# mLSTM chunk matmuls: unpadded queries, 64-row operands per head, new PSUM placement, and float32r causal mask and identity

A Trainium2 kernel in raw Bass, reviewed for correctness before it was run.

## The reference

~~~python
import jax, jax.numpy as jnp
from jax import lax
import numpy as np
D_MODEL = 1024
BATCH = 1
SEQ = 1024
DEPTH = 1
ATTN_HEADS = 16
ATTN_KV_HEADS = 4
ATTN_HEAD_DIM = 64
ATTN_GROUPS = ATTN_HEADS // ATTN_KV_HEADS
ATTN_WIDTH = ATTN_HEADS * ATTN_HEAD_DIM
ATTN_KV_WIDTH = ATTN_KV_HEADS * ATTN_HEAD_DIM
WINDOW = 128
ATTN_BLOCK = 128
MLSTM_HEADS = 8
MLSTM_QK_DIM = 64
MLSTM_V_DIM = 128
MLSTM_QK_WIDTH = MLSTM_HEADS * MLSTM_QK_DIM
MLSTM_V_WIDTH = MLSTM_HEADS * MLSTM_V_DIM
MLSTM_CHUNK = 64
CONV_WIDTH = 4
FORGET_BIAS_LO = 3.0
FORGET_BIAS_HI = 6.0
M_INIT = -1e30
RMS_EPS = 1e-6
SPLIT_SIZES = (ATTN_WIDTH, ATTN_KV_WIDTH, ATTN_KV_WIDTH, ATTN_WIDTH,
               MLSTM_QK_WIDTH, MLSTM_QK_WIDTH, MLSTM_V_WIDTH, MLSTM_HEADS, MLSTM_HEADS,
               MLSTM_V_WIDTH, MLSTM_V_WIDTH, D_MODEL, D_MODEL)
SPLIT_IDX = tuple(sum(SPLIT_SIZES[:i + 1]) for i in range(len(SPLIT_SIZES) - 1))
PROJ_WIDTH = sum(SPLIT_SIZES)
F_GATE_OFFSET = sum(SPLIT_SIZES[:8])
kernel_name = 'hybrid_swa_sink_mlstm_gated_merge'
def rms_norm(x, w):
    xf = x.astype(jnp.float32)
    y = xf * lax.rsqrt(jnp.mean(xf * xf, axis=-1, keepdims=True) + RMS_EPS)
    return (y * w.astype(jnp.float32)).astype(x.dtype)
def head_rms_norm(h, w):
    y = h * lax.rsqrt(jnp.mean(h * h, axis=-1, keepdims=True) + RMS_EPS)
    return y * w.astype(jnp.float32).reshape(MLSTM_HEADS, MLSTM_V_DIM)
def sliding_window_sink_attention(q, k, v, sinks):
    B, T = q.shape[0], q.shape[1]
    nb = T // ATTN_BLOCK
    qb = q.reshape(B, nb, ATTN_BLOCK, ATTN_KV_HEADS, ATTN_GROUPS, ATTN_HEAD_DIM)
    kb = k.reshape(B, nb, ATTN_BLOCK, ATTN_KV_HEADS, ATTN_HEAD_DIM)
    vb = v.reshape(B, nb, ATTN_BLOCK, ATTN_KV_HEADS, ATTN_HEAD_DIM)
    def with_prev(t):
        prev = jnp.concatenate([jnp.zeros_like(t[:, :1]), t[:, :-1]], axis=1)
        return jnp.concatenate([prev, t], axis=2)
    kw, vw = with_prev(kb), with_prev(vb)
    scores = jnp.einsum('bnqkgd,bnskd->bnkgqs', qb, kw).astype(jnp.float32) * (ATTN_HEAD_DIM ** -0.5)
    blk = jnp.arange(nb)[:, None] * ATTN_BLOCK
    q_pos = blk + jnp.arange(ATTN_BLOCK)[None, :]
    k_pos = blk - ATTN_BLOCK + jnp.arange(2 * ATTN_BLOCK)[None, :]
    rel = q_pos[:, :, None] - k_pos[:, None, :]
    allowed = (rel >= 0) & (rel < WINDOW) & (k_pos[:, None, :] >= 0)
    scores = jnp.where(allowed[None, :, None, None], scores, -jnp.inf)
    sink = sinks.astype(jnp.float32).reshape(ATTN_KV_HEADS, ATTN_GROUPS)[None, None, :, :, None, None]
    sink = jnp.broadcast_to(sink, scores.shape[:-1] + (1,))
    probs = jax.nn.softmax(jnp.concatenate([scores, sink], axis=-1), axis=-1)[..., :-1]
    out = jnp.einsum('bnkgqs,bnskd->bnqkgd', probs.astype(v.dtype), vw)
    return out.reshape(B, T, ATTN_WIDTH)
def causal_depthwise_conv(u, w, b):
    out = lax.conv_general_dilated(u, w[:, None, :], window_strides=(1,),
                                   padding=[(CONV_WIDTH - 1, 0)],
                                   dimension_numbers=('NWC', 'WIO', 'NWC'),
                                   feature_group_count=u.shape[-1])
    return out + b
def mlstm_chunkwise(q, k, v, i_pre, f_pre):
    B, T, H, dk = q.shape
    dv = v.shape[-1]
    nc = T // MLSTM_CHUNK
    def chunked(t):
        return jnp.moveaxis(t.reshape((B, nc, MLSTM_CHUNK) + t.shape[2:]), 3, 1)
    q = chunked(q) * (dk ** -0.5)
    k = chunked(k)
    v = chunked(v)
    ig = chunked(i_pre)
    logf = jax.nn.log_sigmoid(chunked(f_pre))
    b = jnp.cumsum(logf, axis=-1)
    causal = jnp.tril(jnp.ones((MLSTM_CHUNK, MLSTM_CHUNK), dtype=bool))
    log_d = jnp.where(causal, b[..., :, None] - b[..., None, :] + ig[..., None, :], -jnp.inf)
    g = b[..., -1]
    a = g[..., None] - b + ig
    m_loc = jnp.max(a, axis=-1)
    wts = jnp.exp(a - m_loc[..., None])
    c_loc = jnp.einsum('bhcl,bhclv,bhclk->bhcvk', wts, v, k)
    n_loc = jnp.einsum('bhcl,bhclk->bhck', wts, k)
    def step(carry, inp):
        c, n, m = carry
        g_c, m_l, c_l, n_l = inp
        m_new = jnp.maximum(g_c + m, m_l)
        s_prev = jnp.exp(g_c + m - m_new)
        s_loc = jnp.exp(m_l - m_new)
        c_new = s_prev[..., None, None] * c + s_loc[..., None, None] * c_l
        n_new = s_prev[..., None] * n + s_loc[..., None] * n_l
        return (c_new, n_new, m_new), (c, n, m)
    init = (jnp.zeros((B, H, dv, dk), q.dtype), jnp.zeros((B, H, dk), q.dtype),
            jnp.full((B, H), M_INIT, q.dtype))
    xs = (jnp.moveaxis(g, 2, 0), jnp.moveaxis(m_loc, 2, 0),
          jnp.moveaxis(c_loc, 2, 0), jnp.moveaxis(n_loc, 2, 0))
    _, (c_prev, n_prev, m_prev) = lax.scan(step, init, xs)
    c_prev = jnp.moveaxis(c_prev, 0, 2)
    n_prev = jnp.moveaxis(n_prev, 0, 2)
    m_prev = jnp.moveaxis(m_prev, 0, 2)
    m_inter = b + m_prev[..., None]
    m_row = jnp.maximum(m_inter, jnp.max(log_d, axis=-1))
    s = jnp.einsum('bhclk,bhcsk->bhcls', q, k) * jnp.exp(log_d - m_row[..., None])
    inter = jnp.exp(m_inter - m_row)
    num = jnp.einsum('bhcls,bhcsv->bhclv', s, v) + inter[..., None] * jnp.einsum('bhcvk,bhclk->bhclv', c_prev, q)
    den = jnp.sum(s, axis=-1) + inter * jnp.einsum('bhck,bhclk->bhcl', n_prev, q)
    h = num / jnp.maximum(jnp.abs(den), jnp.exp(-m_row))[..., None]
    return jnp.moveaxis(h, 1, 3).reshape(B, T, H, dv)
def hybrid_layer(x, norm_w, w_in, b_in, attn_sinks, conv_w, conv_b, mlstm_norm_w,
                 w_branch_attn, w_branch_mlstm, w_out):
    B, T, _ = x.shape
    f32 = jnp.float32
    h = rms_norm(x, norm_w)
    proj = jnp.einsum('btd,de->bte', h, w_in) + b_in
    (a_q, a_k, a_v, a_z, m_q, m_k, m_v, m_i, m_f, m_o, m_z,
     g_attn, g_mlstm) = jnp.split(proj, SPLIT_IDX, axis=-1)
    attn = sliding_window_sink_attention(a_q.reshape(B, T, ATTN_HEADS, ATTN_HEAD_DIM),
                                         a_k.reshape(B, T, ATTN_KV_HEADS, ATTN_HEAD_DIM),
                                         a_v.reshape(B, T, ATTN_KV_HEADS, ATTN_HEAD_DIM),
                                         attn_sinks)
    branch_a = jnp.einsum('bte,ed->btd', attn * jax.nn.silu(a_z), w_branch_attn)
    qk = jax.nn.silu(causal_depthwise_conv(jnp.concatenate([m_q, m_k], axis=-1), conv_w, conv_b))
    mq, mk = jnp.split(qk, 2, axis=-1)
    h_tilde = mlstm_chunkwise(mq.reshape(B, T, MLSTM_HEADS, MLSTM_QK_DIM).astype(f32),
                              mk.reshape(B, T, MLSTM_HEADS, MLSTM_QK_DIM).astype(f32),
                              m_v.reshape(B, T, MLSTM_HEADS, MLSTM_V_DIM).astype(f32),
                              m_i.astype(f32), m_f.astype(f32))
    h_m = head_rms_norm(h_tilde, mlstm_norm_w).reshape(B, T, MLSTM_V_WIDTH).astype(x.dtype)
    h_m = jax.nn.sigmoid(m_o) * h_m * jax.nn.silu(m_z)
    branch_m = jnp.einsum('bte,ed->btd', h_m, w_branch_mlstm)
    merged = jax.nn.sigmoid(g_attn) * branch_a + jax.nn.sigmoid(g_mlstm) * branch_m
    return x + jnp.einsum('btd,de->bte', merged, w_out)
def setup_inputs(seed: int = 0) -> dict:
    key = jax.random.key(seed)
    ks = jax.random.split(key, 12)
    nrm = jax.random.normal
    x = nrm(ks[0], (BATCH, SEQ, D_MODEL), jnp.float32)
    norm_w = 1.0 + 0.02 * nrm(ks[1], (DEPTH, D_MODEL), jnp.float32)
    w_in = nrm(ks[2], (DEPTH, D_MODEL, PROJ_WIDTH), jnp.float32) * (D_MODEL ** -0.5)
    b_in = 0.01 * nrm(ks[3], (DEPTH, PROJ_WIDTH), jnp.float32)
    b_in = b_in.at[:, F_GATE_OFFSET:F_GATE_OFFSET + MLSTM_HEADS].add(
        jnp.linspace(FORGET_BIAS_LO, FORGET_BIAS_HI, MLSTM_HEADS, dtype=jnp.float32))
    attn_sinks = 0.5 * nrm(ks[4], (DEPTH, ATTN_HEADS), jnp.float32)
    conv_w = nrm(ks[5], (DEPTH, CONV_WIDTH, 2 * MLSTM_QK_WIDTH), jnp.float32) * (CONV_WIDTH ** -0.5)
    conv_b = 0.01 * nrm(ks[6], (DEPTH, 2 * MLSTM_QK_WIDTH), jnp.float32)
    mlstm_norm_w = 1.0 + 0.02 * nrm(ks[7], (DEPTH, MLSTM_V_WIDTH), jnp.float32)
    w_branch_attn = nrm(ks[8], (DEPTH, ATTN_WIDTH, D_MODEL), jnp.float32) * (ATTN_WIDTH ** -0.5)
    w_branch_mlstm = nrm(ks[9], (DEPTH, MLSTM_V_WIDTH, D_MODEL), jnp.float32) * (MLSTM_V_WIDTH ** -0.5)
    w_out = nrm(ks[10], (DEPTH, D_MODEL, D_MODEL), jnp.float32) * (D_MODEL ** -0.5)
    final_norm_w = 1.0 + 0.02 * nrm(ks[11], (D_MODEL,), jnp.float32)
    return {'x': x, 'norm_w': norm_w, 'w_in': w_in, 'b_in': b_in, 'attn_sinks': attn_sinks,
            'conv_w': conv_w, 'conv_b': conv_b, 'mlstm_norm_w': mlstm_norm_w,
            'w_branch_attn': w_branch_attn, 'w_branch_mlstm': w_branch_mlstm,
            'w_out': w_out, 'final_norm_w': final_norm_w}
def reference(x, norm_w, w_in, b_in, attn_sinks, conv_w, conv_b, mlstm_norm_w,
              w_branch_attn, w_branch_mlstm, w_out, final_norm_w):
    for layer in range(DEPTH):
        x = hybrid_layer(x, norm_w[layer], w_in[layer], b_in[layer], attn_sinks[layer],
                         conv_w[layer], conv_b[layer], mlstm_norm_w[layer],
                         w_branch_attn[layer], w_branch_mlstm[layer], w_out[layer])
    return rms_norm(x, final_norm_w)
_drawn_inputs = setup_inputs
def setup_inputs(seed=0):
    import zlib
    import numpy as np
    out = dict(_drawn_inputs(seed))
    spreads = {}
    factors = {'norm_w': 6.757,
     'attn_sinks': 200.0,
     'conv_b': 64.0,
     'mlstm_norm_w': 110.849,
     'final_norm_w': 22.621}
    for name, (base, spread) in spreads.items():
        noise = np.random.default_rng([zlib.crc32(name.encode()), seed]).standard_normal(out[name].shape)
        drawn = base * np.exp(spread * noise) if base else spread * noise
        out[name] = __import__('jax').numpy.asarray(drawn.astype(out[name].dtype))
    for name, factor in factors.items():
        out[name] = (out[name] * factor).astype(out[name].dtype)
    return out
~~~

## The kernel before

This version passed the check below.

Parts that the change does not touch are left out, as marked.

~~~python
import concourse.bass as bass
from concourse import mybir
from contextlib import ExitStack
F32 = mybir.dt.float32
F32R = mybir.dt.float32r
BF16 = mybir.dt.bfloat16
I8 = mybir.dt.int8
ALU = mybir.AluOpType
ACT = mybir.ActivationFunctionType
AXX = mybir.AxisListType.X
ds = bass.ds
P = 128
D = 1024
T = 1024
KT = D // P
NB = T // P
HEADS, KV, HD = 16, 4, 64
GR = HEADS // KV
MH, MK, MV = 8, 64, 128
PAIRS = MH // 2
EPS = 1e-6
NEG = -1e30
BANK = 512
Q0, K0, V0, Z0 = 0, 1024, 1280, 1536
MQ0, MK0, MV0, MI0, MF0, MO0, MZ0, GA0, GM0 = 2560, 3072, 3584, 4608, 4616, 4624, 5648, 6672, 7696
R_Q, R_K, R_V, R_Z, R_MQ, R_MK, R_MV, R_O, R_MZ, R_GA, R_GM = 0, 8, 10, 12, 20, 24, 28, 36, 44, 52, 60
R_NORM, R_MNORM, R_CONVW, R_CONVB, ROWS = 68, 76, 84, 116, 124
S1, S2, S3, S4, S5 = 0, 5, 29, 37, 77
S6 = 85
GATES = 1
TERMS = 3
MMS = 2 * KT * TERMS
COPIED = 5
# ... lines 34 to 44 left out
        body(i)
def build(nc, x, norm_w, w_in, b_in, sinks, conv_w, conv_b, mnorm_w, wba, wbm, w_out, fnorm_w, out):
    ctx = ExitStack()
    with ctx:
        def sb(name, shape, dt=F32, stack=None):
            return (stack or ctx).enter_context(nc.sbuf_tensor(name, shape, dt))
        def sem(name):
            return ctx.enter_context(nc.semaphore(name))
        hT_hi = sb("hT_hi", [P, KT, T], F32R)
        hT_lo = sb("hT_lo", [P, KT, T], F32R)
        w_raw = sb("w_raw", [P, 2, KT, P])
        w_hi = [sb(f"w_hi{s}", [P, KT, P], F32R) for s in range(2)]
        w_lo = [sb(f"w_lo{s}", [P, KT, P], F32R) for s in range(2)]
        ev = [sb(f"ev{s}", [P, T]) for s in range(2)]
        ident = sb("ident", [P, P])
        ident_b = sb("ident_b", [P, P], BF16)
        par = sb("par", [P, ROWS])
        par_half = sb("par_half", [P, ROWS])
        from_prev = sb("from_prev", [P, P], I8)
        cur_T = sb("cur_T", [P, P])
        prev_T = sb("prev_T", [P, P])
        causal = sb("causal", [P, P], BF16)
        ones_r = sb("ones_r", [40, P], F32R)
        head_col = sb("head_col", [40, MH])
        pair_mask = sb("pair_mask", [MH, PAIRS, NB])
        decay_rows = sb("decay_rows", [MH, PAIRS, NB])
        decay_tab = sb("decay_tab", [P, PAIRS, NB])
        gate_bias = sb("gate_bias", [40, 1])
        sink_tab = sb("sink_tab", [P, HEADS])
        zero_col = sb("zero_col", [P, 1])
        neg_col = sb("neg_col", [P, 1])
        sumsq = sb("sumsq", [P, 2 * NB])
        rstd = sb("rstd", [P, 2 * NB])
        m_before = sb("m_before", [MH, NB])
        decay = sb("decay", [MH, NB])
        row_max = sb("row_max", [P, GR])
        neg_max = sb("neg_max", [P, GR])
# ... lines 82 to 96 left out
        (gate_T, c_split), (th0,) = aliased([
            [("gate_T", [P, NB, 4, MH]), ("c_split", [40, T])],
            [("th0", [P, T])]])
        ctx.enter_context(nc.sbuf_tensor("hold_gates", [P, 5, 2 * P], F32))
        (xs,), gt, (U,), (wo_hi,) = aliased([
            [("xs", [P, NB, T])],
            [(f"gt{i}", [P, T]) for i in range(7)] + [("gt_r", [P, T], F32R)],
            [("U", [P, KT, T])],
            [("wo_hi", [P, KT, T], F32R)]])
        ctx.enter_context(nc.sbuf_tensor("hold_u", [P, KT, T], F32))
        att, (u_hi, u_lo), ml, (merged, wo_lo, th1), (_, wo_raw) = aliased([
            [("k_dup", [P, KV, T]), ("v_tok", [P, NB, KV * HD]), ("k_hi", [P, T], F32R), ("k_lo", [P, T], F32R), ("v_head", [P, NB, HD]),
             ("q_split", [P, GR, T], F32R), ("silu_z", [P, 2, T]),
             ("probs0", [P, GR, P]), ("probs1", [P, GR, P]), ("pT_cur", [P, GR, P]), ("pT_prev", [P, GR, P])],
            [("u_hi", [P, KT, T], F32R), ("u_lo", [P, KT, T], F32R)],
            [("raw_q", [P, T + 3]), ("raw_k", [P, T + 3]), ("mq_pad", [P, 2, T]), ("mk_T", [P, T]),
             ("v1", [P, NB, 2, MV + 1]), ("h_tok", [P, NB, 2, MV + 1]), ("gates", [P, 2, T]), ("z_buf", [P, T]),
             ("tanh_buf", [P, T]), ("dmat", [P, 2, P]), ("s_T", [P, 2, P]), ("inter", [P, 2, MV + 1]),
             ("k_w", [P, 2, MK]), ("state", [P, MV + 1]), ("c_heads", [40, 2, T], F32R), ("junk", [P, MV])],
            [("merged", [P, KT, T]), ("wo_lo", [P, KT, T], F32R), ("th1", [P, T])],
            [("under_merged", [P, KT, T]), ("wo_raw", [P, KT, T])]])
        k_dup, v_tok, k_hi, k_lo, v_head, q_split, silu_z, probs0, probs1, pT_cur, pT_prev = att
        probs = [probs0, probs1]
        param_rows = pT_prev[:, 0, :]
        ones8 = pT_cur[0:MH, 0, :]
        parity_sel = pT_cur[0:MH, 1, :]
        (raw_q, raw_k, mq_pad, mk_T, v1, h_tok, gates, z_buf, tanh_buf, dmat, s_T, inter, k_w, state,
         c_heads, junk) = ml
        g_i, g_f, g_t1, g_t2, g_t3, g_t4, g_t5 = gt[:7]
        c_hi = gt[7]
        ps = ctx.enter_context(nc.psum_tensor("ps", [P, 8, BANK], F32))
        BANKS = [[0, 2, 4, 5, 6, 7, 1, 3], [4, 5, 1, 3, 6, 7, 4, 5]]
        FRESH = 6
        X = [4, 5, 6, 7]
        def dense_ps(t):
            return ps[:, 2 * slot(t):2 * slot(t) + 2, :].rearrange("p b n -> p (b n)")
        scr_a = nc.dram_tensor("branch_a_scratch", [KT, P, T], F32).ap()
        scr_g = nc.dram_tensor("tanh_gm_scratch", [KT, P, T], F32).ap()
        params_in = sem("params_in")
        bias_in = sem("bias_in")
        x_in = [sem(f"x_in{t}") for t in range(NB)]
        gate_slot_clear = sem("gate_slot_clear")
        w_in_sem = [sem(f"w_landed{s}") for s in range(2)]
        w_split = sem("w_split")
        tile_done = sem("tile_done")
        tile_out = sem("tile_out")
        consts_made = sem("consts_made")
        params_T = sem("params_T")
        params_ready = sem("params_ready")
        x_sumsq = sem("x_sumsq")
# ... lines 147 to 242 left out
        def _(sp):
            for t in range(4):
                sp.dma_start(xs[:, t, :], x_rows[:, t, :]).then_inc(x_in[t], 16)
            for row, src in ((R_Q, b_in[0:MI0]), (R_O, b_in[MO0:GM0 + D]), (R_NORM, norm_w),
                             (R_MNORM, mnorm_w), (R_CONVB, conv_b)):
                rows = src.shape[0] // P
                sp.dma_start(param_rows[row:row + rows, :], src.rearrange("(r n) -> r n", n=P)).then_inc(params_in, 16)
            sp.dma_start(param_rows[R_CONVW:R_CONVW + 32, :],
                          conv_w.rearrange("j (r n) -> (j r) n", n=P)).then_inc(params_in, 16)
# ... lines 252 to 283 left out
            def branch_m_step(i):
# ... lines 285 to 292 left out
                for j in range(2):
                    if later(i):
                        sp.wait_ge(wo_split, used[j])
                    sp.wait_ge(gm_out[j], stored)
                    sp.dma_start(th_gm[j][:], scr_g[ds(rows[j], 1)].rearrange("a p n -> p (a n)")).then_inc(th_in[j], 16)
                    row = ds(rows[j], 1)
                    sp.dma_start(merged[:, row, :], scr_a[row].rearrange("a p n -> p a n")).then_inc(merged_in[j], 16)
# ... lines 300 to 330 left out
            for s in range(2):
# ... lines 332 to 334 left out
                sp.wait_ge(branch_a_out[s], 16 * (KT // 2))
        @block.gpsimd
        def _(pool):
            gate_raw = w_raw[:, slot(GATES), :, 0:P // 2]
            nc.gpsimd.memset(sumsq[:], 0.0)
            nc.gpsimd.memset(gate_raw, 0.0).then_inc(gate_slot_clear, 1)
            def triangle(dst, inside, outside, base, free_step, chan):
                nc.gpsimd.memset(dst, inside)
                pool.drain()
                nc.gpsimd.affine_select(out=dst, in_=dst, compare_op=ALU.is_ge, fill=outside, base=base,
                                        pattern=[[free_step, P]], channel_multiplier=chan)
            nc.gpsimd.memset(ident[:], 0.0)
            nc.gpsimd.memset(zero_col[:], 0.0)
            nc.gpsimd.memset(neg_col[:], NEG)
            pool.drain()
            nc.gpsimd.affine_select(out=ident[:], in_=ident[:], compare_op=ALU.not_equal, fill=1.0, base=0,
                                    pattern=[[-1, P]], channel_multiplier=1)
            triangle(from_prev[:], 1.0, 0.0, -1, 1, -1)
            triangle(cur_T[:], 1.0, 0.0, 0, 1, -1)
            triangle(prev_T[:], 1.0, 0.0, -1, -1, 1)
            triangle(causal[:], 0.0, NEG, 0, 1, -1)
            nc.gpsimd.tensor_copy(ident_b[:], ident[:])
            nc.gpsimd.memset(ones_r[:].bitcast(F32), 1.0)
            nc.gpsimd.memset(ones8, 1.0)
            nc.gpsimd.memset(head_col[:], 0.0)
            nc.gpsimd.memset(parity_sel, 0.0)
            nc.gpsimd.memset(pair_mask[:], 1.0)
            pool.drain()
            for first in (0, 32):
                nc.gpsimd.affine_select(out=head_col[:], in_=head_col[:], compare_op=ALU.not_equal, fill=1.0,
                                        base=-first, pattern=[[-1, MH]], channel_multiplier=1)
                pool.drain()
            for q in range(PAIRS):
                v = parity_sel.rearrange("h (r m) -> h r m", r=2)
                nc.gpsimd.affine_select(out=v, in_=v, compare_op=ALU.not_equal, fill=1.0, base=-2 * q,
                                        pattern=[[-1, 2], [0, MK]], channel_multiplier=1)
                pool.drain()
            nc.gpsimd.affine_select(out=pair_mask[:], in_=pair_mask[:], compare_op=ALU.is_ge, fill=0.0, base=0,
                                    pattern=[[-2, PAIRS], [0, NB]], channel_multiplier=1)
            pool.drain()
            nc.gpsimd.affine_select(out=pair_mask[:], in_=pair_mask[:], compare_op=ALU.is_ge, fill=0.0, base=1,
                                    pattern=[[2, PAIRS], [0, NB]], channel_multiplier=-1).then_inc(consts_made, 1)
            def split(src, hi, lo):
                nc.gpsimd.tensor_tensor(hi, src, zero_col[:].to_broadcast(list(src.shape)), ALU.add)
                pool.drain()
                nc.gpsimd.tensor_tensor(lo, src, hi.bitcast(F32), ALU.subtract).then_inc(w_split, 1)
            def landed(t):
                return 16 * (t // 2 + 1) + (16 if t >= GATES and slot(t) == slot(GATES) else 0)
            def flat(a):
                return a.rearrange("p k n -> p (k n)")
            def split_tiles(first, i, per):
                for j in range(per):
                    s, t = slot(first + j), first + per * i + j
                    pool.wait_ge(w_in_sem[s], landed(first + j) + 8 * per * i)
                    until(pool, tile_done, t - 1)
                    if isinstance(t, int) and t == GATES:
# ... lines 391 to 400 left out
        def _(pe):
            def dense(t, s, lo, hi, rhs_hi=hT_hi, rhs_lo=hT_lo, gate=None, halves=False, half_way=None):
                for m in range(lo, hi):
# ... lines 404 to 414 left out
                    if half_way is not None and m == MMS // 2 - 1:
                        mm.then_inc(half_way, 1)
                if hi == MMS:
                    mm.then_inc(tile_done, 1)
            gate_from = 0
            pe.wait_ge(consts_made, 1)
            pe.wait_ge(params_in, 16 * 6)
            nc.tensor.transpose(ps[:, X[3], 0:ROWS], param_rows[0:ROWS, :], ident[0:ROWS, 0:ROWS]).then_inc(params_T, 1)
            def turn(t, k):
                banks = BANKS[t // 4]
                mm = nc.tensor.transpose(ps[:, banks[k], (t % 4) * P:(t % 4 + 1) * P],
                                         xs[:, t, k * P:(k + 1) * P], ident[:])
                if t % 4 == 3:
                    mm.then_inc(x_turned, 1)
            def turn_tile(t, features):
                pe.wait_ge(x_norm, t + 1)
# ... lines 431 to 438 left out
            def gate_tile(b, lo, hi):
# ... lines 440 to 445 left out
                if b == 1 and hi == 2 * KT:
                    mm.then_inc(tile_done, 1)
            dense(0, 0, 0, MMS // 2, gate=hT_lo_ready)
            gate_tile(0, 0, 6)
# ... lines 450 to 474 left out
            def turn_attention_v(n):
                pe.wait_ge(tile_out, 4 + n)
                for c in range(NB):
                    mm = nc.tensor.transpose(ps[:, X[2 * n + c // 4], (c % 4) * P:(c % 4 + 1) * P],
                                             ev[1 - n][:, c * P:(c + 1) * P], ident[:])
                mm.then_inc(v_turned, 1)
            turn_attention_v(0)
            def scores(n):
# ... lines 483 to 489 left out
            def attention_step(g):
# ... lines 491 to 507 left out
                for n in range(NB + 2):
# ... lines 509 to 520 left out
                    if n >= 2:
# ... lines 522 to 527 left out
                        for r in range(2):
                            o = ps[64 * r:64 * r + 64, X[3], 0:2 * P]
                            mm = nc.tensor.matmul(o, v_head[:, m, :], pT_cur[:, r:GR:2, :], start=True, stop=(m == 0))
                            if m:
                                mm = nc.tensor.matmul(o, v_head[:, m - 1, :], pT_prev[:, r:GR:2, :], start=False, stop=True)
                        mm.then_inc(pv_done, 1)
                    if 1 <= n <= NB:
                        pe.wait_ge(probs_ready, NB * g + n)
                        for h in range(GR):
                            mm = nc.tensor.transpose(ps[:, X[2], h * P:(h + 1) * P], probs[(n - 1) % 2][:, h, :], ident[:])
                        mm.then_inc(probs_turned, 1)
                    if n <= NB:
                        more(lead + (4 * MMS - lead - tail) * (n + 1) // (NB + 1))
# ... lines 541 to 548 left out
            def mlstm_step(p):
# ... lines 550 to 560 left out
                def turn_v(j):
                    pe.wait_ge(tile_out, t0 + 3 + j)
                    for c in range(NB):
                        mm = nc.tensor.transpose(ps[:, X[2 * j + c // 4], (c % 4) * P:(c % 4 + 1) * P],
                                                 ev[j][:, c * P:(c + 1) * P], ident[:])
                    mm.then_inc(m_v_turned, 1)
                if later(p):
                    pe.wait_ge(u_ready, KV + p)
                turn_v(0)
                more(12)
                turn_v(1)
                more(24)
                pe.wait_ge(m_qk, 2 * (p + 1))
                pe.wait_ge(m_tabs, p + 1)
                pe.wait_ge(m_v_ready, 2 * (p + 1))
                each = (5 * MMS - 24) // (2 * NB)
                for c in range(NB):
                    tok = slice(c * P, (c + 1) * P)
                    if c:
                        pe.wait_ge(m_inter, 7 * p + c - 1) if c > 1 else None
                        pe.wait_ge(m_decay, 8 * p + c)
                        pe.wait_ge(m_state, 8 * p + c)
                    nc.tensor.matmul(ps[:, X[0], 0:2 * P], ones_r[:], c_heads[:, :, tok], start=True, stop=False)
                    nc.tensor.matmul(ps[:, X[0], 0:2 * P], ident_b[:],
                                     causal[:].unsqueeze(1).to_broadcast([P, 2, P]), start=False, stop=True)
                    nc.tensor.matmul(ps[:, X[1], 0:2 * P], mk_T[:, tok], mq_pad[:, :, tok], start=True, stop=True)
                    mm = nc.tensor.transpose(ps[:, X[1], 2 * P:3 * P], mk_T[:, tok], ident[:])
                    if c:
                        for j in range(2):
                            mm = nc.tensor.matmul(ps[:, X[3], j * (MV + 1):(j + 1) * (MV + 1)], mq_pad[:, j, tok],
                                                  state[:], start=True, stop=True)
                    mm.then_inc(m_scores, 1)
                    more(24 + each * (2 * c + 1))
                    pe.wait_ge(m_sT, 8 * p + c + 1)
                    for j in range(2):
                        mm = nc.tensor.matmul(ps[:, X[2], j * (MV + 1):(j + 1) * (MV + 1)], s_T[:, j, :], v1[:, c, j, :],
                                              start=True, stop=True)
                    if c < NB - 1:
                        for j in range(2):
                            mm = nc.tensor.matmul(ps[64 * j:64 * j + 64, X[2], 2 * (MV + 1):3 * (MV + 1)], k_w[:, j, :],
                                                  v1[:, c, j, :], start=True, stop=True)
                    mm.then_inc(m_prod, 1)
                    more(24 + each * (2 * c + 2))
                more(6 * MMS - 14)
                pe.wait_ge(m_h, p + 1)
                for j in range(2):
                    for c in range(NB):
                        mm = nc.tensor.transpose(ps[:, X[2 * j + c // 4], (c % 4) * P:(c % 4 + 1) * P],
                                                 h_tok[:, c, j, 0:MV], ident[:])
                mm.then_inc(m_h_turned, 1)
                more(6 * MMS)
            looped(pe, PAIRS, mlstm_step)
            gate_from = KT
            def branch_m_step(i):
                dense(S5 + 2 * i, 1, 0, MMS, gate=u_split, halves=True)
                dense(S5 + 1 + 2 * i, 0, 0, MMS)
            looped(pe, KT // 2, branch_m_step)
            pe.wait_ge(wo_split, KT)
            def out_step(i):
                for j in range(2):
# ... lines 621 to 629 left out
                    for b in range(2):
                        o = ps[:, 2 * s + b, :]
                        part = slice(b * BANK, (b + 1) * BANK)
                        for lo, hi in orders:
# ... lines 634 to 640 left out
                            for k in range(lo, hi):
                                mm = nc.tensor.matmul(o, mt_lo[j][:, k, :], wo_hi[:, k, part], start=False, stop=(k == KT - 1))
                        mm.then_inc(half_done if b == 0 else tile_done, 1)
            looped(pe, NB // 2, out_step)
        @block.scalar
        def _(act):
            A = nc.scalar.activation
# ... lines 648 to 654 left out
            def squares_and_roots(half):
                for t in range(4 * half, 4 * half + 4):
# ... lines 657 to 659 left out
                    if t == 2:
                        act.wait_ge(params_T, 1)
                        A(par[:], ps[:, X[3], 0:ROWS], ACT.Copy)
                        A(par_half[:], ps[:, X[3], 0:ROWS], ACT.Copy, scale=0.5).then_inc(params_ready, 1)
                root(4 * half + 3)
            def high_parts(half):
# ... lines 666 to 706 left out
            def gate_tables():
                act.wait_ge(g_turned, 1)
                for b in range(2):
                    for c in range(4):
                        A(gate_T[:, 4 * b + c],
                          ps[:, X[b], c * P:(c + 1) * P].rearrange("p (q h) -> p q h", h=32)[:, :, 0:MH], ACT.Copy)
                A(decay_tab[:].rearrange("p a b -> p (a b)"), ps[:, X[2], 0:PAIRS * NB], ACT.Copy).then_inc(g_ready, 1)
            def ga_tile(g, j):
                act.wait_ge(tile_done, S2 + 5 + j + 6 * g)
# ... lines 716 to 720 left out
            def attention_step(g):
# ... lines 722 to 724 left out
                for j in range(2):
                    act.wait_ge(tile_done, t0 + 1 + j)
                    for r in range(2):
                        rows = slice(64 * r, 64 * r + 64)
                        A(q_split[0:64, 2 * j + r, :], dense_ps(S2 + j)[rows, :], ACT.Identity,
                          bias=par[rows, ds(R_Q + j + 2 * g, 1)]).then_inc(q_hi_ready, 1)
                    act.wait_ge(q_split_ready, GR * g + 2 * j + 2)
                    act.sem_inc(tile_out, 1)
# ... lines 733 to 745 left out
                for n in range(NB + 2):
                    if n < NB:
                        pr = probs[n % 2]
                        act.wait_ge(scores_done, NB * g + n + 1)
                        if n >= 2:
                            act.wait_ge(probs_turned, NB * g + n - 1)
                        A(pr[:], both_blocks[:, :, 1, :], ACT.Copy).then_inc(cur_copied, 1)
                        act.wait_ge(max_ready, NB * g + n + 1)
                        for h in range(GR):
# ... lines 755 to 757 left out
                    if 2 <= n < COPIED + 2:
                        m = n - 2
                        act.wait_ge(pv_done, NB * g + m + 1)
                        A(U[:, ds(2 * g, 2), m * P:(m + 1) * P], ps[:, X[3], 0:2 * P].rearrange("p (j n) -> p j n", j=2),
                          ACT.Copy).then_inc(attn_ready, 1)
                    if n in (2, 5):
                        z_tile(n // 3)
# ... lines 765 to 769 left out
            for k in range(KT):
                if k % 2 == 0:
                    act.wait_ge(u_ready, k // 2 + 1)
                A(u_hi[:, k, :], U[:, k, :], ACT.Copy).then_inc(u_hi_ready, 1)
            ga_tile(KV - 1, 1)
            def branch_a_step(i):
# ... lines 776 to 794 left out
            def mlstm_step(p):
# ... lines 796 to 802 left out
                if later(p):
                    act.wait_ge(mz_used, 2 * p)
                A(tanh_buf[:], z_buf[:], ACT.Tanh, scale=0.5).then_inc(m_tanh, 1)
                def v_tile(j):
                    act.wait_ge(tile_done, t0 + 3 + j)
# ... lines 808 to 814 left out
                act.wait_ge(m_qk, 2 * p + 1)
                A(tanh_buf[:], mk_T[:], ACT.Tanh, scale=0.5).then_inc(m_tanh, 1)
                v_tile(1)
                def o_tile(j):
# ... lines 819 to 823 left out
                def z_tile(j):
# ... lines 825 to 827 left out
                    else:
                        act.wait_ge(mz_used, 2 * p + 1)
                    A(z_buf[:], dense_ps(S4 + j), ACT.Identity, bias=par[:, ds(R_MZ + j + 2 * p, 1)]).then_inc(tile_out, 1)
                    act.drain()
                    A(tanh_buf[:], z_buf[:], ACT.Tanh, scale=0.5).then_inc(mz_tanh, 1)
                def sum_squares(c):
                    act.drain()
                    act.wait_ge(m_den, 8 * p + c + 1)
                    for j in range(2):
                        if j:
                            act.drain()
                        ins = A(junk[:], h_tok[:, c, j, 0:MV], ACT.Square, scale=den_inv[:, c, j:j + 1],
                                accum_out=sumsq[:, 2 * c + j:2 * c + j + 1])
                    return ins
                for c in range(NB):
                    act.wait_ge(m_scores, 8 * p + c + 1)
                    if c >= 1:
                        act.wait_ge(m_sT, 8 * p + c)
                    for j in range(2):
                        ins = A(dmat[:, j, :], ps[:, X[0], j * P:(j + 1) * P], ACT.Exp, bias=tok_gate[:, c, 0, j:j + 1])
                    ins.then_inc(m_decay, 1)
                    if c:
                        act.wait_ge(m_state, 8 * p + c)
                        for j in range(2):
                            ins = A(inter[:, j, :], ps[:, X[3], j * (MV + 1):(j + 1) * (MV + 1)], ACT.Copy,
                                    scale=tok_gate[:, c, 1, j:j + 1])
                        ins.then_inc(m_inter, 1)
                        sum_squares(c - 1)
                    if c == 1:
                        o_tile(0)
                    if c == 3:
                        o_tile(1)
                    if c == 5:
                        z_tile(0)
                    if c == 7:
                        z_tile(1)
                gm_tile(p, 0)
                sum_squares(NB - 1).then_inc(m_sumsq, 1)
                act.wait_ge(m_var, p + 1)
                A(rstd[:], rstd[:], ACT.Sqrt).then_inc(m_root, 1)
            looped(act, PAIRS, mlstm_step)
            for half in range(2):
                if half == 0:
                    act.wait_ge(h_half_used, PAIRS)
                else:
                    act.wait_ge(tile_done, S5)
                part = slice(half * BANK, (half + 1) * BANK)
                for k in range(KT):
                    if half == 0 and k % 2 == 0:
                        act.wait_ge(u_ready, KV + k // 2 + 1)
                    A(hT_hi[:, k, part], U[:, k, part], ACT.Copy).then_inc(u_hi_ready, 1)
            gm_tile(PAIRS - 1, 1)
            act.wait_ge(u_split, 3 * KT)
            def branch_m_step(i):
                for j in range(2):
# ... lines 883 to 887 left out
                    row = ds(2 * i + j, 1)
                    A(wo_hi[:, row, :], wo_raw[:, row, :], ACT.Copy).then_inc(wo_hi_ready, 1)
                    if last:
                        act.wait_ge(merged_ready, KT - 1)
                        act.wait_ge(tile_done, S6 - 1)
                        A(mt_hi[0][:, 0:KT - 1, :], merged[:, 0:KT - 1, 0:P], ACT.Copy).then_inc(mt_hi_ready, 1)
            branch_m_step(0)
            with act.Fori(1, KT // 2 - 1) as i:
                branch_m_step(i)
            branch_m_step(KT // 2 - 1)
            act.wait_ge(merged_ready, KT)
            A(mt_hi[0][:, KT - 1:KT, :], merged[:, KT - 1:KT, 0:P], ACT.Copy).then_inc(mt_hi_ready, 1)
            act.wait_ge(tile_done, S6)
            def token_tile(n, j):
                A(mt_hi[j], merged[:, :, ds(P * n, P)], ACT.Copy).then_inc(mt_hi_ready, 1)
            token_tile(1, 1)
            act.wait_ge(branch_m, KT)
# ... lines 905 to 924 left out
        def _(dve):
            V = nc.vector
            def variance(t):
                dve.wait_ge(x_sumsq, t + 1)
                V.tensor_scalar(rstd[:, t:t + 1], sumsq[:, t:t + 1], 1.0 / D, EPS, ALU.mult, ALU.add).then_inc(x_var, 1)
            def normalised(t):
                dve.wait_ge(x_root, t + 1)
# ... lines 932 to 949 left out
            V.tensor_tensor(i_, i_, dense_ps(GATES)[64:72, :], ALU.add)
            V.tensor_tensor(f_, f_, dense_ps(GATES)[96:104, :], ALU.add).then_inc(g_sum, 1)
            dve.drain()
            dve.wait_ge(g_log, 1)
# ... lines 954 to 969 left out
            V.tensor_tensor(chunks(logf), chunks(g_t4[0:8, :]),
                            chunks(b_)[:, :, P - 1:P].to_broadcast([MH, NB, P]), ALU.add).then_inc(g_rows, 1)
            V.tensor_copy(c_hi[0:8, :], b_)
            dve.drain()
# ... lines 974 to 981 left out
            def attention_step(g):
# ... lines 983 to 989 left out
                for h in range(GR):
# ... lines 991 to 993 left out
                    V.scalar_tensor_tensor(q_split[64:128, h, :], dense_ps(S2 + j)[rows, :], par[rows, ds(R_Q + j + 2 * g, 1)],
                                           q_split[0:64, h, :].bitcast(F32), ALU.add, ALU.subtract).then_inc(q_split_ready, 1)
                def combine(n):
                    pr = probs[n % 2]
# ... lines 998 to 1061 left out
            dve.drain()
            for k in range(KT):
                dve.wait_ge(u_hi_ready, k + 1)
                V.tensor_tensor(u_lo[:, k, :], U[:, k, :], u_hi[:, k, :].bitcast(F32), ALU.subtract).then_inc(u_split, 1)
            def branch_a_step(i):
                for j in range(2):
                    dve.wait_ge(ga_in[j], 16 * (i + 1))
                    dve.wait_ge(tile_done, S3 + 1 + j + 2 * i)
                    V.scalar_tensor_tensor(ev[j][:], ev[j][:], 1.0, dense_ps(S3 + j), ALU.add, ALU.mult)\
                        .then_inc(branch_a, 1)
            looped(dve, KT // 2, branch_a_step)
            dve.wait_ge(tile_done, S4)
            V.memset(v1[:, :, :, MV:MV + 1], 1.0)
            for raw in (raw_q, raw_k):
                V.memset(raw[:, 0:3], 0.0)
            for r in range(2):
                V.memset(mq_pad[64 * (1 - r):64 * (1 - r) + 64, r, :], 0.0)
            def mlstm_step(p):
                t0 = S4 + 10 * p
                dve.drain()
                dve.wait_ge(tile_out, t0 + 1)
                V.tensor_copy(tok_gate[:], gate_T[:, :, :, ds(2 * p, 2)])
                V.tensor_copy(pair_decay[:], decay_tab[:, ds(p, 1), :].rearrange("p a c -> p (a c)"))
                V.tensor_copy(pair_norm[:], par[:, ds(R_MNORM + 2 * p, 2)])
                for j in range(2):
                    V.tensor_scalar(c_heads[:, j, :], c_split[:], head_col[:, ds(2 * p + j, 1)], None, ALU.mult)
                dve.drain()
                V.tensor_scalar(tok_gate[:, :, 1, :], tok_gate[:, :, 1, :], 0.5 * MK ** -0.5, None, ALU.mult)
                V.tensor_scalar(pair_norm[:], pair_norm[:], 0.25, None, ALU.mult).then_inc(m_tabs, 1)
                for j, (raw, dst) in enumerate(((raw_q, z_buf), (raw_k, mk_T))):
                    dve.wait_ge(tile_out, t0 + 1 + j)
                    tap = lambda n: par[:, ds(R_CONVW + 8 * n + 4 * j + p, 1)]
                    V.tensor_scalar(dst[:], raw[:, 3:T + 3], tap(3), par[:, ds(R_CONVB + 4 * j + p, 1)], ALU.mult, ALU.add)
                    for n in range(3):
                        dve.drain()
                        ins = V.scalar_tensor_tensor(dst[:], raw[:, n:T + n], tap(n), dst[:], ALU.mult, ALU.add)
                    ins.then_inc(m_conv, 1)
                    dve.wait_ge(m_tanh, 2 * p + j + 1)
                    if j == 0:
                        for r in range(2):
                            rows = slice(64 * r, 64 * r + 64)
                            ins = V.scalar_tensor_tensor(mq_pad[rows, r, :], tanh_buf[rows, :], 1.0, z_buf[rows, :],
                                                         ALU.add, ALU.mult)
                    else:
                        ins = V.scalar_tensor_tensor(mk_T[:], tanh_buf[:], 1.0, mk_T[:], ALU.add, ALU.mult)
                    ins.then_inc(m_qk, 1)
                for j in range(2):
                    dve.wait_ge(m_v_turned, 2 * p + j + 1)
                    for b in range(2):
                        ins = V.tensor_copy(v1[:, 4 * b:4 * b + 4, j, 0:MV],
                                            ps[:, X[2 * j + b], :].rearrange("p (c n) -> p c n", n=P))
                    ins.then_inc(m_v_ready, 1)
                def z_part(j):
                    dve.wait_ge(mz_tanh, 2 * p + j + 1)
                    V.scalar_tensor_tensor(gates[:, j, :], gates[:, j, :], 1.0, z_buf[:], ALU.add, ALU.mult)
                    dve.drain()
                    V.scalar_tensor_tensor(gates[:, j, :], tanh_buf[:], 1.0, gates[:, j, :], ALU.add, ALU.mult)\
                        .then_inc(mz_used, 1)
                for c in range(NB):
                    dve.wait_ge(m_decay, 8 * p + c + 1)
                    for j in range(2):
                        V.scalar_tensor_tensor(s_T[:, j, :], ps[:, X[1], j * P:(j + 1) * P], 0.25 * MK ** -0.5,
                                               dmat[:, j, :], ALU.mult, ALU.mult)
                    for j in range(2):
                        ins = V.tensor_scalar(k_w[:, j, :], ps[:, X[1], 2 * P + MK * j:2 * P + MK * (j + 1)],
                                              tok_gate[:, c, 2, j:j + 1], 0.5, ALU.mult, ALU.mult)
                    ins.then_inc(m_sT, 1)
                    dve.wait_ge(m_prod, 8 * p + c + 1)
                    num = ps[:, X[2], 0:2 * (MV + 1)]
                    h_c = h_tok[:, c].rearrange("p j n -> p (j n)")
                    new = ps[:, X[2], 2 * (MV + 1):3 * (MV + 1)]
                    if c == 0:
                        V.tensor_copy(h_c, num)
                        V.tensor_copy(state[:], new).then_inc(m_state, 1)
                    else:
                        if c < NB - 1:
                            V.scalar_tensor_tensor(state[:], state[:], pair_decay[:, c:c + 1], new, ALU.mult, ALU.add)
                        dve.wait_ge(m_inter, 7 * p + c)
                        V.tensor_tensor(h_c, num, inter[:].rearrange("p j n -> p (j n)"), ALU.add).then_inc(m_state, 1)
                    dve.drain()
                    d = h_tok[:, c, :, MV]
                    V.scalar_tensor_tensor(den[:], d, -1.0, d, ALU.mult, ALU.max)
                    dve.drain()
# ... lines 1145 to 1150 left out
                dve.wait_ge(m_sumsq, p + 1)
                V.tensor_scalar(rstd[:], sumsq[:], 1.0 / MV, EPS, ALU.mult, ALU.add).then_inc(m_var, 1)
                dve.wait_ge(m_root, p + 1)
                V.reciprocal(rstd[:], rstd[:])
# ... lines 1155 to 1157 left out
                hv = h_tok[:].rearrange("p c j n -> p (c j) n")[:, :, 0:MV]
                V.tensor_tensor(hv, hv, rstd[:].unsqueeze(2).to_broadcast([P, 2 * NB, MV]), ALU.mult).then_inc(m_h, 1)
                dve.wait_ge(m_h_turned, p + 1)
                for j in range(2):
# ... lines 1162 to 1219 left out
            def out_step(i):
                for j in range(2):
# ... lines 1222 to 1224 left out
                    for half in range(2):
# ... lines 1226 to 1230 left out
                        V.scalar_tensor_tensor(ev[j][:, part], dense_ps(S6 + j)[:, part], 0.5, th_gm[j][:, part],
                                               ALU.mult, ALU.add).then_inc(res_ready, 1)
                    r = rstd[:, j:j + 1]
                    dve.wait_ge(res_sumsq, 4 * i + 2 * j + 2)
                    V.tensor_tensor(r, sumsq[:, 2 * j:2 * j + 1], sumsq[:, 2 * j + 1:2 * j + 2], ALU.add)
                    dve.drain()
                    V.tensor_scalar(r, r, 1.0 / D, EPS, ALU.mult, ALU.add).then_inc(res_var, 1)
                    if not (isinstance(i, int) and i == NB // 2 - 1):
                        token_tile(2 * (i + 1) + j, j)
# ... lines 1240 to 1250 left out
def kernel(x, norm_w, w_in, b_in, attn_sinks, conv_w, conv_b, mlstm_norm_w, w_branch_attn, w_branch_mlstm,
# ... lines 1252 to 1261 left out
    for name, a in ins.items():
        a = np.ascontiguousarray(a)
        arrays[f"in_{name}"] = a
        args.append(nc.dram_tensor(f"in_{name}", a.shape, mybir.dt.from_np(a.dtype), kind="ExternalInput").ap())
    args.append(nc.dram_tensor("out", (T, D), F32, kind="ExternalOutput").ap())
# ... lines 1267 to 1270 left out
~~~

## The change

The zero-padded query buffer `mq_pad` becomes one dense tile `mq_T`. The two heads of a pair contract over their own 64 partitions, so the score and state matmuls of the two heads can occupy separate row halves of the PE array. Their outputs go to four different PSUM banks, and the key transpose moves behind them to carry the `m_scores` increment. The causal mask and its identity become float32r, so the mask matmul has the dtype of the decay matmul it accumulates onto.

~~~diff
--- before.py
+++ after.py
@@ -56,15 +56,16 @@
         w_hi = [sb(f"w_hi{s}", [P, KT, P], F32R) for s in range(2)]
         w_lo = [sb(f"w_lo{s}", [P, KT, P], F32R) for s in range(2)]
         ev = [sb(f"ev{s}", [P, T]) for s in range(2)]
         ident = sb("ident", [P, P])
-        ident_b = sb("ident_b", [P, P], BF16)
+        ident_r = sb("ident_r", [P, P], F32R)
         par = sb("par", [P, ROWS])
         par_half = sb("par_half", [P, ROWS])
         from_prev = sb("from_prev", [P, P], I8)
         cur_T = sb("cur_T", [P, P])
         prev_T = sb("prev_T", [P, P])
-        causal = sb("causal", [P, P], BF16)
+        causal = sb("causal", [P, P], F32R)
+        causal_f = sb("causal_f", [P, P])
         ones_r = sb("ones_r", [40, P], F32R)
         head_col = sb("head_col", [40, MH])
         pair_mask = sb("pair_mask", [MH, PAIRS, NB])
         decay_rows = sb("decay_rows", [MH, PAIRS, NB])
@@ -108,9 +109,9 @@
             [("k_dup", [P, KV, T]), ("v_tok", [P, NB, KV * HD]), ("k_hi", [P, T], F32R), ("k_lo", [P, T], F32R), ("v_head", [P, NB, HD]),
              ("q_split", [P, GR, T], F32R), ("silu_z", [P, 2, T]),
              ("probs0", [P, GR, P]), ("probs1", [P, GR, P]), ("pT_cur", [P, GR, P]), ("pT_prev", [P, GR, P])],
             [("u_hi", [P, KT, T], F32R), ("u_lo", [P, KT, T], F32R)],
-            [("raw_q", [P, T + 3]), ("raw_k", [P, T + 3]), ("mq_pad", [P, 2, T]), ("mk_T", [P, T]),
+            [("raw_q", [P, T + 3]), ("raw_k", [P, T + 3]), ("mq_T", [P, T]), ("mk_T", [P, T]),
              ("v1", [P, NB, 2, MV + 1]), ("h_tok", [P, NB, 2, MV + 1]), ("gates", [P, 2, T]), ("z_buf", [P, T]),
              ("tanh_buf", [P, T]), ("dmat", [P, 2, P]), ("s_T", [P, 2, P]), ("inter", [P, 2, MV + 1]),
              ("k_w", [P, 2, MK]), ("state", [P, MV + 1]), ("c_heads", [40, 2, T], F32R), ("junk", [P, MV])],
             [("merged", [P, KT, T]), ("wo_lo", [P, KT, T], F32R), ("th1", [P, T])],
@@ -119,16 +120,18 @@
         probs = [probs0, probs1]
         param_rows = pT_prev[:, 0, :]
         ones8 = pT_cur[0:MH, 0, :]
         parity_sel = pT_cur[0:MH, 1, :]
-        (raw_q, raw_k, mq_pad, mk_T, v1, h_tok, gates, z_buf, tanh_buf, dmat, s_T, inter, k_w, state,
+        (raw_q, raw_k, mq_T, mk_T, v1, h_tok, gates, z_buf, tanh_buf, dmat, s_T, inter, k_w, state,
          c_heads, junk) = ml
         g_i, g_f, g_t1, g_t2, g_t3, g_t4, g_t5 = gt[:7]
         c_hi = gt[7]
         ps = ctx.enter_context(nc.psum_tensor("ps", [P, 8, BANK], F32))
         BANKS = [[0, 2, 4, 5, 6, 7, 1, 3], [4, 5, 1, 3, 6, 7, 4, 5]]
         FRESH = 6
         X = [4, 5, 6, 7]
+        qk_ps = [ps[:, X[1], 0:P], ps[:, X[2], 0:P]]
+        inter_ps = [ps[:, X[0], 2 * P:2 * P + MV + 1], ps[:, X[3], 0:MV + 1]]
         def dense_ps(t):
             return ps[:, 2 * slot(t):2 * slot(t) + 2, :].rearrange("p b n -> p (b n)")
         scr_a = nc.dram_tensor("branch_a_scratch", [KT, P, T], F32).ap()
         scr_g = nc.dram_tensor("tanh_gm_scratch", [KT, P, T], F32).ap()
@@ -351,10 +354,12 @@
                                     pattern=[[-1, P]], channel_multiplier=1)
             triangle(from_prev[:], 1.0, 0.0, -1, 1, -1)
             triangle(cur_T[:], 1.0, 0.0, 0, 1, -1)
             triangle(prev_T[:], 1.0, 0.0, -1, -1, 1)
-            triangle(causal[:], 0.0, NEG, 0, 1, -1)
-            nc.gpsimd.tensor_copy(ident_b[:], ident[:])
+            triangle(causal_f[:], 0.0, NEG, 0, 1, -1)
+            pool.drain()
+            nc.gpsimd.tensor_copy(causal[:], causal_f[:])
+            nc.gpsimd.tensor_copy(ident_r[:], ident[:])
             nc.gpsimd.memset(ones_r[:].bitcast(F32), 1.0)
             nc.gpsimd.memset(ones8, 1.0)
             nc.gpsimd.memset(head_col[:], 0.0)
             nc.gpsimd.memset(parity_sel, 0.0)
@@ -580,16 +585,18 @@
                         pe.wait_ge(m_inter, 7 * p + c - 1) if c > 1 else None
                         pe.wait_ge(m_decay, 8 * p + c)
                         pe.wait_ge(m_state, 8 * p + c)
                     nc.tensor.matmul(ps[:, X[0], 0:2 * P], ones_r[:], c_heads[:, :, tok], start=True, stop=False)
-                    nc.tensor.matmul(ps[:, X[0], 0:2 * P], ident_b[:],
+                    nc.tensor.matmul(ps[:, X[0], 0:2 * P], ident_r[:],
                                      causal[:].unsqueeze(1).to_broadcast([P, 2, P]), start=False, stop=True)
-                    nc.tensor.matmul(ps[:, X[1], 0:2 * P], mk_T[:, tok], mq_pad[:, :, tok], start=True, stop=True)
-                    mm = nc.tensor.transpose(ps[:, X[1], 2 * P:3 * P], mk_T[:, tok], ident[:])
+                    for j in range(2):
+                        rows = slice(64 * j, 64 * j + 64)
+                        nc.tensor.matmul(qk_ps[j], mk_T[rows, tok], mq_T[rows, tok], start=True, stop=True)
                     if c:
                         for j in range(2):
-                            mm = nc.tensor.matmul(ps[:, X[3], j * (MV + 1):(j + 1) * (MV + 1)], mq_pad[:, j, tok],
-                                                  state[:], start=True, stop=True)
+                            rows = slice(64 * j, 64 * j + 64)
+                            nc.tensor.matmul(inter_ps[j], mq_T[rows, tok], state[rows, :], start=True, stop=True)
+                    mm = nc.tensor.transpose(ps[:, X[1], P:2 * P], mk_T[:, tok], ident[:])
                     mm.then_inc(m_scores, 1)
                     more(24 + each * (2 * c + 1))
                     pe.wait_ge(m_sT, 8 * p + c + 1)
                     for j in range(2):
@@ -848,9 +855,9 @@
                     ins.then_inc(m_decay, 1)
                     if c:
                         act.wait_ge(m_state, 8 * p + c)
                         for j in range(2):
-                            ins = A(inter[:, j, :], ps[:, X[3], j * (MV + 1):(j + 1) * (MV + 1)], ACT.Copy,
+                            ins = A(inter[:, j, :], inter_ps[j], ACT.Copy,
                                     scale=tok_gate[:, c, 1, j:j + 1])
                         ins.then_inc(m_inter, 1)
                         sum_squares(c - 1)
                     if c == 1:
@@ -1073,10 +1080,8 @@
             dve.wait_ge(tile_done, S4)
             V.memset(v1[:, :, :, MV:MV + 1], 1.0)
             for raw in (raw_q, raw_k):
                 V.memset(raw[:, 0:3], 0.0)
-            for r in range(2):
-                V.memset(mq_pad[64 * (1 - r):64 * (1 - r) + 64, r, :], 0.0)
             def mlstm_step(p):
                 t0 = S4 + 10 * p
                 dve.drain()
                 dve.wait_ge(tile_out, t0 + 1)
@@ -1097,12 +1102,9 @@
                         ins = V.scalar_tensor_tensor(dst[:], raw[:, n:T + n], tap(n), dst[:], ALU.mult, ALU.add)
                     ins.then_inc(m_conv, 1)
                     dve.wait_ge(m_tanh, 2 * p + j + 1)
                     if j == 0:
-                        for r in range(2):
-                            rows = slice(64 * r, 64 * r + 64)
-                            ins = V.scalar_tensor_tensor(mq_pad[rows, r, :], tanh_buf[rows, :], 1.0, z_buf[rows, :],
-                                                         ALU.add, ALU.mult)
+                        ins = V.scalar_tensor_tensor(mq_T[:], tanh_buf[:], 1.0, z_buf[:], ALU.add, ALU.mult)
                     else:
                         ins = V.scalar_tensor_tensor(mk_T[:], tanh_buf[:], 1.0, mk_T[:], ALU.add, ALU.mult)
                     ins.then_inc(m_qk, 1)
                 for j in range(2):
@@ -1119,12 +1121,12 @@
                         .then_inc(mz_used, 1)
                 for c in range(NB):
                     dve.wait_ge(m_decay, 8 * p + c + 1)
                     for j in range(2):
-                        V.scalar_tensor_tensor(s_T[:, j, :], ps[:, X[1], j * P:(j + 1) * P], 0.25 * MK ** -0.5,
+                        V.scalar_tensor_tensor(s_T[:, j, :], qk_ps[j], 0.25 * MK ** -0.5,
                                                dmat[:, j, :], ALU.mult, ALU.mult)
                     for j in range(2):
-                        ins = V.tensor_scalar(k_w[:, j, :], ps[:, X[1], 2 * P + MK * j:2 * P + MK * (j + 1)],
+                        ins = V.tensor_scalar(k_w[:, j, :], ps[:, X[1], P + MK * j:P + MK * (j + 1)],
                                               tok_gate[:, c, 2, j:j + 1], 0.5, ALU.mult, ALU.mult)
                     ins.then_inc(m_sT, 1)
                     dve.wait_ge(m_prod, 8 * p + c + 1)
                     num = ps[:, X[2], 0:2 * (MV + 1)]
~~~

## The check

The check is the build for the chip, then a run in the instruction-level simulator with its race detector on. The run must end, and the outputs must be finite and agree with the reference within bounds. The ways it can end:

A. it passes
B. a data race: two accesses to the same memory (SBUF, PSUM or DRAM) that nothing orders, a PSUM bank conflict among them
C. a semaphore race: a wait that different increments can meet, or an increment or clear that is not ordered with a wait and can change what the wait sees
D. deadlock or hang: instructions wait on each other for ever, whether the build finds the cycle, the simulator stops, or the run times out
E. NaN or inf turns up in an output or on the way
F. wrong values: finite, but they differ from the reference by more than the check allows
G. a read of memory that was never written or still holds another tile's data, or an access out of bounds
H. the build refuses the kernel: no space, an operand or instruction that the hardware rules do not allow, or a check of the builder such as low-precision accumulation
I. the chip stops the program with an error

## The review, before the run

**PSUM banks.** The changed lines move data among X[0]..X[3], which are banks 4 to 7.

- X[0] holds the decay group at 0:256, then `inter_ps[0]` at 256:385, inside the 512 columns. The decay group has stopped before the second `start=True`. That start clears only written bits, not data (Trainium skill, "PSUM — Partial Sum Buffer"). The old X[1] and X[3] already carried several starts per bank.
- ACT reads both parts of X[0]. PE rewrites the bank in chunk c after `m_decay` 8p+c and, for c>1, `m_inter` 7p+c-1. Both cover chunk c-1. Chunk 0 has no inter part, so the missing wait at c=1 is right.
- X[1] holds `qk_ps[0]` at 0:128 and the key transpose at 128:256. DVE reads both before `m_sT`. The `k_w` slice moved to `P + MK * j`, which matches.
- X[2] is the most exposed bank. `qk_ps[1]` now lands where `num` lies, earlier than PE used to write there.
  - For c>0, PE first waits `m_state` 8p+c. DVE attaches that increment to the last reader of X[2] in chunk c-1: the `new` copy at c=0, and `h_c` otherwise. In-order DVE completion covers the earlier reader, a pattern the kernel already used for `state`.
  - For c=0, PE waits `m_v_ready` 2(p+1), behind the V copies out of X[2] and X[3].
  - Inside a chunk, `num` is written only after `m_sT` 8p+c+1, which follows the `s_T` read.
- X[3] holds only `inter_ps[1]`, guarded as before.
- At the pair's end, DVE has passed `m_inter` 7p+7 before `m_h`. The transposes into all four banks wait on `m_h`.

**Row tiles.** Writes from different row tiles of one tiling mode must not meet unordered in one bank and quadrant. Rows 0–63 write X[1], then X[0]; rows 64–127 write X[2], then X[3]. No bank is shared between halves. The full-height transpose into X[1] comes last, so its increment covers every matmul before it.

**Semaphores.** `m_scores`, `m_qk`, `m_sT`, `m_state` and `m_inter` keep 1, 2, 1, 1 and 1 increments per chunk or pair (`m_inter` only for c>0). `m_qk` still gets one increment per `j`. No wait was added, so there is no new cycle.

**Layout and arithmetic.** Head j sits on partitions 64j to 64j+63 in `mk_T`, `mq_T` and `state`, because `new` is written by `ps[64*j:64*j+64, ...]`. Contracting 64 rows equals the old padded product. Both operands start at partition 0 or 64, which is legal. The removed memset served only the padding.

**`mq_T` hazards.** `z_buf` is complete before its use through `m_conv` and `m_tanh`. PE reads of `mq_T` precede `m_h`, and DVE rewrites it only in the next pair, past `m_h_turned`.

**Constants.** `causal_f` is drained before its copy to `causal`; `ident` is long finished. Later pool drains precede `consts_made`, and PE waits on that. -1e30 stays finite in float32r, and zero products add nothing. The N=256 float32r matmul already existed for `ones_r`.

**Space.** The constants grow by 1024 bytes per partition. The `ml` list shrinks, but the `merged` list (69632) sets the size of its region, so nothing is regained. Rounded to 32 bytes, the visible tensors come to 102848 + 5120 + 32768 + 69632 = 210368 before the change and 211392 after. About 208 KiB, or 212992, is usable, leaving roughly 1600 for tensors in the unshown lines. `tok_gate` and a handful of small columns need about 600.

**Shifted addresses.** Everything after `mk_T`'s predecessor moves down by 4096 bytes relative to `merged` and `wo_raw`. The visible loads are gated on `gm_out` and other late semaphores. Writes into `ml` start after `tile_done` S4.

The least trusted place is the SBUF budget together with the shifted overlay against the `wo_raw` loads, because part of each is not shown. Next is X[2], which closes on `m_state`.

Chances: A 83%, B 5%, C 1%, D 1%, E 1%, F 2%, G 1%, H 5%, I 1%.
Forecast: A.

## The result

The version passed the check. It also gave the right result on a Trainium2 chip.

## An earlier try

An earlier version of this change failed with a data race:

~~~text
PsumBankConflict: PSUM bank conflict (core 0): PE WRITE(ps) and the earlier PE WRITE(ps) both use PSUM bank 4, partitions 0-31, and nothing orders them: the earlier instruction is PE instruction #2587 and engine PE is only synchronized with PE instructions through #2574. PSUM collision: two Tensor Engine matmuls from different row tiles (stationary operands at SBUF partitions 0 and 64, tiling mode 64x128) write the same PSUM bank quadrant (partitions 0-127 and 0-127) without ordering. The PE array runs different row tiles of one tiling mode concurrently; on trn2 this is NRT error 1004 (PSUM_COLLISION) at 4 or more fp32 columns per matmul and silently wrong sums at 1-2 columns. Order the two with a semaphore wait, or put them on different banks. (neuron-cc's scheduler fences such pairs, in a pass concourse does not run; Tile serializes the accesses to each PSUM bank.)
Prior Instruction I-2705 :  PE Matmult wait:S[m_v_ready]>=2 out=[dt.float32@ps_set+2048:[[4096, 128], [1, 256]]] in=[dt.float32r@c_heads_set:[[2048, 40], [1024, 2], [1, 128]], dt.float32r@ones_r_set:[[128, 40], [1, 128]]] start_tensor_calc=True stop_tensor_calc=False tile_size=(64, 128) tile_position=(0, 0) 
[cut]
~~~

From that version to this one:

~~~diff
--- before.py
+++ after.py
@@ -123,20 +123,20 @@
         parity_sel = pT_cur[0:MH, 1, :]
         (raw_q, raw_k, mq_T, mk_T, v1, h_tok, gates, z_buf, tanh_buf, dmat, s_T, inter, k_w, state,
          c_heads, junk) = ml
         g_i, g_f, g_t1, g_t2, g_t3, g_t4, g_t5 = gt[:7]
         c_hi = gt[7]
         ps = ctx.enter_context(nc.psum_tensor("ps", [P, 8, BANK], F32))
         BANKS = [[0, 2, 4, 5, 6, 7, 1, 3], [4, 5, 1, 3, 6, 7, 4, 5]]
         FRESH = 6
         X = [4, 5, 6, 7]
-        qk_ps = [ps[:, X[1], 0:P], ps[:, X[0], 2 * P:3 * P]]
-        inter_ps = [ps[:, X[3], 0:MV + 1], ps[:, X[1], 2 * P:2 * P + MV + 1]]
+        qk_ps = [ps[:, X[1], 0:P], ps[:, X[2], 0:P]]
+        inter_ps = [ps[:, X[0], 2 * P:2 * P + MV + 1], ps[:, X[3], 0:MV + 1]]
         def dense_ps(t):
             return ps[:, 2 * slot(t):2 * slot(t) + 2, :].rearrange("p b n -> p (b n)")
         scr_a = nc.dram_tensor("branch_a_scratch", [KT, P, T], F32).ap()
         scr_g = nc.dram_tensor("tanh_gm_scratch", [KT, P, T], F32).ap()
         params_in = sem("params_in")
         bias_in = sem("bias_in")
         x_in = [sem(f"x_in{t}") for t in range(NB)]
         gate_slot_clear = sem("gate_slot_clear")
         w_in_sem = [sem(f"w_landed{s}") for s in range(2)]
~~~

## Why

**Row tiles and PSUM banks decide this change, and the earlier try shows it.** The new matmuls contract over `rows = slice(64 * j, 64 * j + 64)`, so head 0 uses the row tile at partition 0 and head 1 the one at 64. The decay matmul `nc.tensor.matmul(ps[:, X[0], 0:2 * P], ones_r[:], c_heads[:, :, tok], ...)` has only 40 rows. The tool printed it with `tile_size=(64, 128) tile_position=(0, 0)`, so it too is a row tile at 0, and it writes bank 4.

The earlier try had `qk_ps[1]` at `ps[:, X[0], 2 * P:3 * P]`, so a matmul with operands at partition 64 wrote bank 4 as well. The report names bank 4 and stationary operands "at SBUF partitions 0 and 64". The prior instruction waits `S[m_v_ready]>=2`, which is `2 * (p + 1)` at p=0. It reads `c_heads` from its start, so it belongs to chunk 0. There the only write to X[0] from row tile 64 was `qk_ps[1]`. The later instruction is cut off, so that is an inference from the code. The columns were disjoint (0:256 and 256:384). That did not help, because a collision goes by bank and quadrant.

The full-height mask matmul stands between the two in code order. The checker still reported that nothing orders them, so an intervening matmul on the same engine did not count as a fence.

The present placement gives each bank one row tile within a chunk:

- X[0]: decay (0), the full-height mask, `inter_ps[0]` (0).
- X[1]: `qk_ps[0]` (0), then the full-height key transpose.
- X[2]: `qk_ps[1]` (64), then the full-height products, issued after `pe.wait_ge(m_sT, 8 * p + c + 1)`.
- X[3]: `inter_ps[1]` (64).

Exchanging only the two `inter_ps` entries would put row tile 64 back into X[0] beside the decay matmul. That was not run. The earlier try also had `qk_ps[0]` and `inter_ps[1]` together in X[1]. The printed report does not reach that pair.

**X[2] across chunks.** `qk_ps[1]` covers columns where `num` of the previous chunk lies. PE waits `pe.wait_ge(m_state, 8 * p + c)`. DVE raises `m_state` once per chunk, eight per pair, on the last read of X[2]: the `state` copy after the `h_c` copy at c=0, the `h_c` add otherwise. For c=0, `pe.wait_ge(m_v_ready, 2 * (p + 1))` follows the copies into `v1`. Without the `m_state` wait, PE could overwrite `num` before it was read; not run.

**X[0] across chunks.** ACT now reads `inter_ps[0]` there. `m_inter` rises seven times per pair, and `pe.wait_ge(m_inter, 7 * p + c - 1) if c > 1` covers chunk c-1. Chunk 0 has no such read, and `m_decay` covers its `Exp`.

**Written bits.** The decay group ends with the mask matmul before `inter_ps[0]` starts in the same bank. The new start clears bits, not data, and nothing accumulates onto the decay columns afterwards.

**Completion.** The key transpose is now the last matmul before `mm.then_inc(m_scores, 1)` in every chunk. Matmuls finish in program order (the Trainium skill, "TensorE: Matmul & The Clock Gate"), so that increment covers both heads. `k_w` was moved to `P + MK * j` with the transpose; the old offset would have read columns that this chunk no longer writes (not run).

**Values.** The padded half was zero, so a 64-row contraction is the same product. `state` already has head j on rows 64j to 64j+63, from `ps[64 * j:64 * j + 64, X[2], ...]`.

Not settled: whether the float32r mask was needed, since the bf16 mask also passed, and whether the change is faster.

## On a chip

The result states that this version was also right on a Trainium2 chip, so little is left open here; no timing was shown. By the skill page "PSUM — Partial Sum Buffer", a row-tile collision gives error 1004 at 4 or more fp32 columns, but only wrong sums at 1 or 2, and these matmuls have at least 128 columns.

## The review in hindsight

The forecast was right. The step that decided it was the row-tile paragraph: "Rows 0–63 write X[1], then X[0]; rows 64–127 write X[2], then X[3]. No bank is shared between halves." That is the property the earlier try lacked.

There is one real gap. That list names only the per-head matmuls. The 40-row decay matmul is also a row tile at partition 0 and writes X[0]; it was one party to the earlier collision. The shape of `ones_r`, `[40, P]`, shows it. The conclusion survived because X[0] is given to `inter_ps[0]`, also at partition 0, but the review did not work that out. The X[0] bullets discussed columns, written bits and the waits that guard ACT's reads, not row tiles.

The least-trusted place was set at the SBUF budget and the shifted overlay. Both held. The evidence points to the bank assignment as the place where a small slip fails. The count of `m_state` and `m_inter` against the waits was right.

## What to carry to other kernels

When a matmul is cut to fewer than 128 contraction rows, list every matmul near it with its row tile, including older ones that are short for other reasons, and check that no PSUM bank and quadrant receives two different row tiles of one tiling mode without, between them, a wait or an explicit drain on PE that covers the first one's completion. Disjoint columns do not help, and in the failed try a full-height matmul standing between the two was not accepted as ordering. When a PSUM output moves to another bank, follow its readers' column offsets, and recount the waits that guard the bank it enters.
